# A change to a kernel

A Trainium2 kernel in raw Bass. Each change is traced through the code before it is run; then its result is given, and at the end why.

## The inputs

From the reference program:

~~~python
D_MODEL = 2048
BATCH = 1
SEQ = 256
DEPTH = 1
CHUNK = 64
EPS = 1e-6
RW_HEADS = 16
RW_HEAD_DIM = 64
RW_WIDTH = RW_HEADS * RW_HEAD_DIM
RW_DECAY_RANK = 64
RW_ICL_RANK = 64
RW_GATE_RANK = 160
RW_GN_EPS = 64e-5
RW_SPLITS = (RW_WIDTH, RW_WIDTH, RW_WIDTH, RW_DECAY_RANK, RW_ICL_RANK, RW_GATE_RANK)
RW_IN = 3 * RW_WIDTH + RW_DECAY_RANK + RW_ICL_RANK + RW_GATE_RANK
SA_HEADS = 16
SA_HEAD_DIM = 64
SA_WIDTH = SA_HEADS * SA_HEAD_DIM
SA_SCALE = SA_HEAD_DIM ** -0.5
KV_RANK = 256
IDX_HEADS = 8
IDX_DIM = 64
IDX_SCALE = (IDX_HEADS * IDX_DIM) ** -0.5
TOPK_MAX = 256
Q_BLOCK = 128
REL_BUCKETS = 32
REL_MAX_DIST = 1024
N_BRANCHES = 2
IN_SPLITS = (RW_IN, SA_WIDTH, KV_RANK, IDX_HEADS * IDX_DIM, IDX_DIM, IDX_HEADS, N_BRANCHES * D_MODEL)
IN_TOTAL = RW_IN + SA_WIDTH + KV_RANK + IDX_HEADS * IDX_DIM + IDX_DIM + IDX_HEADS + N_BRANCHES * D_MODEL
PEER_HEADS = 8
PEER_KEYS = 128
PEER_EXPERTS = PEER_KEYS * PEER_KEYS
PEER_QDIM = 256
PEER_HALF = PEER_QDIM // 2
def setup_inputs(seed=0):
    out = dict(first_inputs(seed))
    for name, value in second_inputs(seed + 1).items():
        if name != "x":
            out[name + "_2"] = value
    return out
def setup_inputs(seed=0):
    import zlib
    import numpy as np
    out = dict(_drawn_inputs(seed))
    spreads = {}
    factors = {'ln_x_w': 2.918,
     'kv_norm_g': 3.665,
     'a_out_norm_w_2': 4.53,
     'kv_norm_w_2': 4.888,
     'kv_f_bias_2': 2.699,
     'k_norm_w_2': 8.0,
     'b_norm_w_2': 4.749,
     'b_q_norm_w_2': 8.0,
     'b_out_norm_w_2': 6.084}
    for name, (base, spread) in spreads.items():
        noise = np.random.default_rng([zlib.crc32(name.encode()), seed]).standard_normal(out[name].shape)
        drawn = base * np.exp(spread * noise) if base else spread * noise
        out[name] = __import__('jax').numpy.asarray(drawn.astype(out[name].dtype))
    for name, factor in factors.items():
        out[name] = (out[name] * factor).astype(out[name].dtype)
    return out
~~~

## The kernel

This version passes the check below. Parts that the changes do not touch are left out, as marked.

~~~python
import math
import numpy as np
P = 128
T = 256
NT = T // P
D = 2048
KC = D // P
UNIT = 2048
SLOTS = 4
EPS = 1e-6
NEG = -1e30
TAKEN = -2e30
# ... lines 13 to 30 left out
PK = 128
# ... lines 32 to 50 left out
def constants():
# ... lines 52 to 61 left out
    c["anti"] = f(u + t == P - 1)
    c["tri"] = f(u <= t)
    c["ones"] = np.ones((P, P), np.float32)
    p, j, tt = np.meshgrid(np.arange(P), np.arange(8), np.arange(16), indexing="ij")
# ... lines 66 to 89 left out
def build(nc, dram, consts):
# ... lines 91 to 100 left out
    def S(name):
        if name not in sems:
            sems[name] = nc.alloc_semaphore(name)
        return sems[name]
# ... lines 105 to 122 left out
    PS = nc.alloc_psum_tensor("PS", (P, 8, 512), F32)
# ... lines 124 to 228 left out
            if ending:
                ending(j * 2 + c)
        if first:
            begin(eng, split, name, kc, skip)
        pairs = n // 2
        looped = pairs - 1 if last and n % 2 == 0 else pairs
        if looped > 1:
            with eng.Fori(0, looped) as j:
                one(j, 0)
                one(j, 1)
        elif looped == 1:
            one(0, 0)
            one(0, 1)
        if looped < pairs:
            one(pairs - 1, 0)
            one(pairs - 1, 1, False)
        if n % 2:
            one(pairs, 0, not last)
    def to(dst, off=0):
        def f_for(eng, is_act):
            def f(tt, bank, c, par):
                o = dst[:, tt, ds(c * 512 + off, 512)]
                return eng.copy(o, bank) if is_act else eng.tensor_copy(o, bank)
            return f
        return f_for
    HC = 512
    NH = 8
    RKV = sb("RKV", (P, 6 * NT * HC))
    zs_at = bump[0]
    zs = sb("zs", (P, NT, 288))
    oT = sb("oT", (P, 8, T))
    keep = bump[0]
    gates = scratch("gates_dram", (NT, P, 2 * D))
    bdram = scratch("bias_dram", (16, 512))
    part_of = lambda m: RKV[:, m * NT * HC:(m + 1) * NT * HC].rearrange("p (t c) -> p t c", t=NT)
    early, late, A1 = base, base + 3 * NT * HC * 4, bump[0]
    A2 = A1 + 20480
    def at_(off, name, shape, dt=F32):
        return over(name, shape, dt, A1 + off)
    wuk = over("wuk", (P, 2, RW), F32, early)
    kvr = over("kvr", (P, NT, 328), F32, early + 8192)
    kvg = over("kvg", (P, 256), F32, early + 8192 + 2624)
    bias = over("bias", (P, 4, 2, T), F32, late)
    limit = over("limit", (P, NT, T), F32, late + 8192)
    work = over("work", (P, 2, T), F32, late + 8192 + 2048)
    kT = over("kT", (P, 8, T), F32, x_at)
# ... lines 275 to 281 stand in the diff
    pT = at_(18432, "pT", (P, 4, P))
    wuv = at_(20480, "wuv", (P, 2, RW))
    relu = at_(28672, "relu", (P, 8, T))
    cn = at_(36864, "cn", (P, NT, 256))
    iqr = at_(38912, "iqr", (P, NT, 512))
    bline = at_(38912, "bline", (16, 512))
    iqT = at_(43008, "iqT", (P, 4, T))
    bucket = at_(43008, "bucket", (32, 512))
    cT = at_(47104, "cT", (P, 2, T))
    sqj = at_(47104, "sqj", (P, 256))
    qr1 = at_(49152, "qr1", (P, NT, 512))
    qr = (qr0, qr1)
    ikT = at_(53248, "ikT", (P, T))
    ik2 = at_(54272, "ik2", (P, NT, P))
    score = at_(55296, "score", (P, T))
    mixr = at_(36864, "mixr", (P, 512))
    prev = at_(38912, "prev", (P, NT, 512))
    prev_z = at_(38912, "prev_z", (P, NT, 288))
    EM = at_(0, "EM", (P, 4, 2, P))
    Ei = at_(4096, "Ei", (P, HC))
    Es = at_(6144, "Es", (P, HC))
    AT = at_(8192, "AT", (P, 4, 2, P))
    BK = at_(12288, "BK", (P, 4, 2, P))
    one1 = at_(8192, "one1", (P, NH, P))
    one2 = at_(12288, "one2", (P, NH, P))
    FT = at_(8192, "FT", (P, NCH, 4, HD))
    RWT = at_(12288, "RWT", (P, 4, P))
    En = at_(16384, "En", (P, HC))
    sg = at_(18432, "sg", (P, HC))
    WU = at_(16384, "WU", (P, NH, P))
    aa = at_(20480, "aa", (P, HC))
    k4 = at_(22528, "k4", (P, HC))
    kk = at_(24576, "kk", (P, HC))
    bb = at_(26624, "bb", (P, HC))
    TT = at_(28672, "TT", (P, NH, P))
    gst = at_(32768, "gst", (P, NT, 512))
    ST0 = at_(36864, "ST0", (P, 4, P))
    lwlb = at_(38912, "lwlb", (P, 2, HC))
    par = at_(43008, "par", (P, 3, HC))
    up = at_(49152, "up", (P, HC))
    gup1 = at_(51200, "gup1", (P, HC))
    gup2 = at_(53248, "gup2", (P, HC))
    zT = at_(55296, "zT", (P, NT, P))
    zgT = at_(56320, "zgT", (P, NT, P))
    zgT2 = at_(57344, "zgT2", (P, NT, P))
    small = A1 + 58368
    anti = over("anti", (P, P), F32, small)
    TC = over("TC", (P, NH, 16), F32, small)
    offm = over("offm", (P, P), F32, small + 512)
    blockm = over("blockm", (P, P), F32, small + 1024)
    i2 = over("i2", (P, HD), F32, small + 1536)
    PC = over("PC", (P, 4, NCH), F32, small + 1792)
    s8 = over("s8", (P, 8, NH), F32, small + 1856)
    iw = over("iw", (P, NT, 8), F32, small + 2112)
    iwr = over("iwr", (P, NT, 8), F32, small + 2176)
    relb = over("relb", (32, 16), F32, small + 2240)
    top8 = over("top8", (P, 8), F32, small + 2304)
    st = over("st", (P, 8), F32, small + 2336)
    dst_ = over("dst", (P, 4, 2), F32, small + 2368)
    assert small + 2400 <= hi_base, (small, hi_base)
    Lp = over("Lp", (P, 16, 16), F32, zs_at)
    Xs = over("Xs", (P, 8, 16), F32, zs_at + 1024)
    terms = over("terms", (P, 8, 16), F32, zs_at + 1536)
    LM = x[:].rearrange("p t d -> p (t d)").rearrange("p (h m c) -> p h m c", h=NH, m=4)
    mixed = at_(0, "mixed", (P, NT, D))
    ga = [at_(20480 + 4096 * i, f"ga{i}", (P, NT, 512)) for i in range(2)]
    mb = [at_(28672 + 4096 * i, f"mb{i}", (P, NT, 512)) for i in range(2)]
    Ld = scratch("L_dram", (NH, 8, 16, 16))
    Td = scratch("T_dram", (NH, 8, 16, 16))
    mixed_dram = scratch("mixed_dram", (NT, P, D))
    h3 = lambda ap: ap.rearrange("p (h c) -> p h c", h=NH)
    per_head = lambda i: s8[:, i, :].unsqueeze(2).broadcast_to((P, NH, HD))
    hs = [slice(h * HD, (h + 1) * HD) for h in range(NH)]
    half = lambda h: slice(64 * (h % 2), 64 * (h % 2) + 64)
    rows = [slice(CH * c, CH * c + CH) for c in range(NCH)]
    RB, RSTEP, LASTU, DSAU = 35.25, 12, 95, 36
    LMB = (3, 4, 6, 7)
    XBANK = ((3, 4), (5, 6), (7, 2), (3, 4))
    junk = at_(0, "junk", (P, D))
    def due(u, g, o):
        n = (u + g / 4 - RB - o) / RSTEP
        return [int(n)] if 0 <= n < 4 and n == int(n) else []
    def late_due(u, g, o, o3):
        return [n for n in due(u, g, o) if n < 3] + [n for n in due(u, g, o3) if n == 3]
    def state_of(n, c):
        return rkv_of(n)[1].rearrange("p (q k) -> p q k", q=4) if c % 2 else ST0[:]
    def rkv_of(n):
        hf, i = divmod(n, 2)
        return [part_of(3 * hf + k)[:, i, :] for k in range(3)]
    WIN, OUT = 76, 92
    WIDTH = {0: 328, 4: 288}
# ... lines 373 to 378 stand in the diff
            def bias_in(p):
                tt, j = tile_of(p)
                w = P * (tt + 1)
                if p >= 4:
                    sp.wait_ge(S("qk_read"), p - 3)
                sp.dma_start(bias[:, p % 4, :, 0:w],
                             bass.AP(bdram.tensor, 2 * j * 512 + P - P * tt, [[1, P], [512, 2], [1, w]]))\
                    .then_inc(S(f"bias_in{p % 4}"), 16)
            def mix_in(m):
                if m >= 5:
                    sp.wait_ge(S("scaled"), m - 4)
                n = WIDTH.get(m, 512)
                o = C_ZS if m == 4 else (m - 5) % 3 * RW + (m - 5) // 3 * HC
                sp.dma_start(mixr[:, 0:n], bcast("shift_mix", n, o)).then_inc(S("mixr"), 16)
            def half_row(name, hf):
                return dram[name].rearrange("(a n) -> a n", a=1)[:, hf * HC:(hf + 1) * HC]
            def ups(hf):
                if hf:
                    sp.wait_ge(S("up_ps"), 2)
                sp.dma_start(up[:], dram["up"][:, hf * HC:(hf + 1) * HC]).then_inc(S("up_in"), 16)
                sp.dma_start(gup2[32:33, :], half_row("w0", hf)).then_inc(S("up_in"), 16)
                sp.dma_start(gup2[64:65, :], half_row("a0", hf)).then_inc(S("up_in"), 16)
            def gups(hf):
                if hf:
                    sp.wait_ge(S("gt_ps"), 2)
                sp.dma_start(gup1[:], dram["gate_up"][0:P, hf * HC:(hf + 1) * HC]).then_inc(S("gup_in"), 16)
                sp.dma_start(gup2[0:32, :], dram["gate_up"][P:P + 32, hf * HC:(hf + 1) * HC]).then_inc(S("gup_in"), 16)
            def pars(hf):
                if hf:
                    sp.wait_ge(S("bonus"), 2)
                for k, name in enumerate(("k_k", "k_a", "r_k")):
                    sp.dma_start(par[:, k, :], half_row(name, hf).broadcast_to((P, HC))).then_inc(S("par_in"), 16)
            def lines(hf):
                if hf:
                    sp.wait_ge(S("y_done"), 2)
                else:
                    sp.wait_ge(S("mixed"), 7)
                for k, name in enumerate(("ln_x_w", "ln_x_b")):
                    sp.dma_start(lwlb[:, k, :], half_row(name, hf).broadcast_to((P, HC))).then_inc(S("ln_in"), 16)
            def steps_out(n):
                sp.wait_ge(S("LM_sb"), 8 * n + 8)
                for b in range(8):
                    r = slice(16 * b, 16 * b + 16)
                    sp.dma_start(Ld[:, b].rearrange("h s t -> s h t"), LM[r, :, 0, r]).then_inc(S("L_out"), 16)
            def gate_b(c):
# ... lines 424 to 452 left out
            tables = (((wuk[:], dram["w_uk"]),), ((wuv[:], dram["w_uv"]),),
                      ((limit[:].rearrange("p t s -> p (t s)"), consts["limit"]), (anti[:], consts["anti"])))
            for u in range(LASTU):
# ... lines 456 to 470 left out
                if u - 1 in PAIR and PAIR[u - 1] < 12:
                    bias_in(PAIR[u - 1] + 4)
# ... lines 473 to 501 left out
        def _(t):
# ... lines 503 to 535 left out
            def turn_c():
# ... lines 537 to 543 left out
                nc.tensor.matmul(PS[:, 4, T:T + 16], anti[:], iw[:].rearrange("p t h -> p (t h)"), start=True, stop=True)\
# ... lines 545 to 551 left out
                    for r in range(2):
                        m = nc.tensor.matmul(PS[:, b, (pr % 2) * T:(pr % 2 + 1) * T], wuk[:, r, pr * P:(pr + 1) * P],
                                             cT[:, r, :], start=(r == 0), stop=(r == 1))
                m.then_inc(S("kT_ps"), 1)
            def values(tt):
                t.wait_ge(S("kT_sb"), tt + 1)
                for hf in range(2):
                    for r in range(2):
                        m = nc.tensor.matmul(PS[:, 4 + 2 * tt + hf, :], cT[:, r, tt * P:(tt + 1) * P],
                                             wuv[:, r, hf * 512:(hf + 1) * 512], start=(r == 0), stop=(r == 1))
                m.then_inc(S("vv_ps"), 1)
            def turn_iq():
                t.wait_ge(S("iq_in"), 1)
                t.wait_ge(S("vv_sb"), 1)
                t.wait_ge(S("kT_sb"), 2)
                for tt in range(NT):
                    for k in range(4):
                        m = nc.tensor.matmul(PS[:, 3 + tt, k * P:(k + 1) * P], iqr[:, tt, k * P:(k + 1) * P], anti[:], start=True, stop=True)
                m.then_inc(S("iq_ps"), 1)
            def index(tt):
                t.wait_ge(S("iq_T"), 1)
                t.wait_ge(S("vv_sb"), 2)
                if tt:
                    t.wait_ge(S("idx_relu"), 1)
                w = P * (tt + 1)
                for h in range(8):
                    r = slice(64 * (h % 2), 64 * (h % 2) + 64)
                    at = h // 2 * w
                    bk = (3 if tt and h % 2 == 0 else 5 + (1 - tt) * (h % 2)) + at // 512
                    m = nc.tensor.matmul(PS[:, bk, at % 512:at % 512 + w], iqT[r, h // 2, tt * P:(tt + 1) * P],
                                         ikT[r, 0:w], start=True, stop=True)
                m.then_inc(S("idx_ps"), 1)
            def turn_q(i):
                t.wait_ge(S("q_in"), i + 1)
                if i == 0:
                    t.wait_ge(S("idx_relu"), 2)
                else:
                    t.wait_ge(S("qk_read"), 2)
                for tt in range(NT):
                    b = (7, 3)[tt] if i == 0 else 3 + tt
                    for k in range(4):
                        m = nc.tensor.matmul(PS[:, b, k * P:(k + 1) * P], qr[i][:, tt, k * P:(k + 1) * P], anti[:], start=True, stop=True)
                m.then_inc(S("q_ps"), 1)
            def qk(p):
                tt, j = tile_of(p)
                w = P * (tt + 1)
                if p == 0:
# ... lines 599 to 606 stand in the diff
                    r = slice(64 * e, 64 * e + 64)
                    m = nc.tensor.matmul(PS[:, 3 + e, 0:w], qT[r, j, tt * P:(tt + 1) * P], kT[r, j, 0:w], start=True, stop=True)
                m.then_inc(S("qk"), 1)
            def turn_p(p):
                tt, j = tile_of(p)
                t.wait_ge(S("pn"), p + 1)
                for e in range(2):
                    for k in range(tt + 1):
                        m = nc.tensor.transpose(PS[:, 5, (e * (tt + 1) + k) * P:(e * (tt + 1) + k + 1) * P],
                                                pn[:, e, k * P:(k + 1) * P], ident[:])
                m.then_inc(S("pT_ps"), 1)
            def pv(p):
# ... lines 619 to 637 stand in the diff
                for tt in range(NT):
                    cs = slice(tt * P, (tt + 1) * P)
                    nc.tensor.transpose(PS[:, 3, cs], zs[:, tt, 0:P], ident[:])
                    nc.tensor.transpose(PS[:, 3, 2 * P + tt * P:3 * P + tt * P], zs[:, tt, P:2 * P], ident[:])
                    m = nc.tensor.transpose(PS[0:32, 4, cs], zs[:, tt, 2 * P:288], ident[:])
                m.then_inc(S("z_ps"), 1)
            mm_ = nc.tensor.matmul
            def ups(n):
                hf, i = divmod(n, 2)
                b = 5 if n == 0 else 4
                t.wait_ge(S("z_T"), 1)
# ... lines 649 to 655 stand in the diff
                mm_(PS[:, 6, :], zgT2[32:33, 0, :], gup2[32:33, :], start=True, stop=False)
                mm_(PS[:, 6, :], zT[0:64, i, :], up[0:64, :], start=False, stop=True)
                mm_(PS[:, b, :], zgT2[64:65, 0, :], gup2[64:65, :], start=True, stop=False)
                mm_(PS[:, b, :], zT[64:P, i, :], up[64:P, :], start=False, stop=True).then_inc(S("up_ps"), 1)
            def sums(n):
                t.wait_ge(S("sig"), n + 1)
                t.wait_ge(S("a_sb"), n + 1)
                t.wait_ge(S("masks_in"), 64)
                if n == 0:
                    t.wait_ge(S("o_T"), 2)
                else:
                    t.wait_ge(S("ST_sb"), 4 * n)
                mm_(PS[:, 7, :], incl3[:, 1, :], sg[:], start=True, stop=True)
                mm_(PS[:, 4, :], incl3[:, 0, :], sg[:], start=True, stop=True)
                mm_(PS[:, 6, :], incl3[:, 2, :], sg[:], start=True, stop=True)
                for h in range(NH):
                    m = mm_(PS[half(h), 3, h // 2 * NCH:(h // 2 + 1) * NCH], sg[:, hs[h]], chunk[:], start=True, stop=True)
                m.then_inc(S("G_ps"), 1)
            def turns(n):
                t.wait_ge(S("prep"), n + 1)
                for q in range(4):
                    for k in range(4):
                        src = (EM[:, q, 0, :], Ei[:, q * P:(q + 1) * P], sg[:, q * P:(q + 1) * P], En[:, q * P:(q + 1) * P])[k]
                        col = (q % 2) * 256 + (k % 2) * P
                        m = nc.tensor.transpose(PS[:, 3 * (k // 2) + 3 + q // 2, col:col + P], src, ident[:])
                m.then_inc(S("turn_ps"), 1)
            def levels(n, hh):
                t.wait_ge(S("AT_sb"), n + 1)
                t.wait_ge(S("BK_sb"), n + 1)
                for h in hh:
                    if h >= 4:
                        t.wait_ge(S("LM_sb"), 8 * n + h - 3)
                    r, b = half(h), LMB[h % 4]
                    rhs = AT[r, h // 2].rearrange("p a c -> p (a c)")
                    mm_(PS[:, b, 0:256], BK[r, h // 2, 0, :], rhs, start=True, stop=True)
                    mm_(PS[:, b, 256:512], BK[r, h // 2, 1, :], rhs, start=True, stop=True).then_inc(S("LM_ps"), 1)
            def values_in(n):
                t.wait_ge(S("LM_sb"), 8 * n + 8)
                if n:
                    t.wait_ge(S("Y_sb"), n)
                for h in range(NH):
                    m = mm_(PS[:, 5, hs[h]], LM[:, h, 2, :], rkv_of(n)[2][:, hs[h]], start=True, stop=True)
                m.then_inc(S("MV_ps"), 1)
            def gates_up(n):
                hf, i = divmod(n, 2)
# ... lines 701 to 706 left out
            def first(n):
# ... lines 708 to 713 left out
                for h in range(NH):
                    m = mm_(PS[:, 3 + h // 4, h % 4 * P:(h % 4 + 1) * P].rearrange("p (a c) -> p a c", a=2), TT[:, h, :], EM[:, h // 2, :, half(h)], start=True, stop=True)
# ... lines 716 to 728 left out
            def states(n):
                t.wait_ge(S("W_a"), n + 1)
                t.wait_ge(S("W_v"), n + 1)
                for c, r in enumerate(rows):
                    for h in range(NH):
                        m = mm_(PS[half(h), (5, 6, 7, 3)[c], hs[h // 2]], WU[r, h, 0:HD], bb[r, hs[h]], start=True, stop=True)
                m.then_inc(S("F_ps"), 1)
            def inflow(n, c):
                r, v_ = rows[c], rkv_of(n)[2]
                zero = n % 2 == 0 and c == 0
                for h in range(NH):
                    o = PS[half(h), (7, 3)[c % 2], hs[h // 2]]
# ... lines 741 to 744 left out
            def reads(n):
                for h in range(NH):
                    o = PS[half(h), 4, h // 2 * P:(h // 2 + 1) * P]
# ... lines 748 to 755 left out
            def chain(n, c):
# ... lines 757 to 761 left out
                for h in range(NH):
                    if not zero:
                        m = mm_(PS[half(h), (7, 3)[c % 2], hs[h // 2]], FT[half(h), c, h // 2, :], state_of(n, c)[half(h), h // 2, half(h)],
# ... lines 765 to 770 left out
                for q in range(4):
                    if not zero:
                        m = mm_(PS[r, 5, q * P:(q + 1) * P], RWT[:, q, r], state_of(n, c)[:, q, :], start=False, stop=q == 3)
                if c == 3:
                    m.then_inc(S("Y_ps"), 1)
                else:
                    inflow(n, c + 1)
            def turn_y(n):
                hf, i = divmod(n, 2)
                t.wait_ge(S("y_done"), n + 1)
                for k in range(4):
                    m = nc.tensor.transpose(PS[:, (6, 7, 4, 7)[n], k * P:(k + 1) * P], rkv_of(n)[0][:, k * P:(k + 1) * P], ident[:])
                m.then_inc(S("ya_ps"), 1)
            def turn_x(c):
                t.wait_ge(S(f"x_in{c}"), 32 if c == 0 else 16)
                for tt in range(NT):
                    if c == 3:
                        t.wait_ge(S("x_lo"), tt + 1)
                    for k in range(4):
                        m = nc.tensor.transpose(PS[:, XBANK[c][tt], k * P:(k + 1) * P], x[:, tt, (4 * c + k) * P:(4 * c + k + 1) * P], ident[:])
                    m.then_inc(S("x_turn"), 1)
            def turn_mixed(c):
                t.wait_ge(S("mix_used"), c + 1)
                for tt in range(NT):
                    if c >= 2:
                        t.wait_ge(S("xm_lo"), 2 * (c - 2) + tt + 1)
                    for k in range(4):
                        m = nc.tensor.transpose(PS[:, 3 + 2 * (c % 2) + tt, k * P:(k + 1) * P], mixed[:, tt, (4 * c + k) * P:(4 * c + k + 1) * P], ident[:])
                    m.then_inc(S("xm_turn"), 1)
            for c in range(4):
                turn_x(c)
            for u in range(LASTU):
                b = u - 1
                if u >= WIN + 11 and (u - WIN) % 2:
                    turn_mixed((u - WIN - 11) // 2)
                if b == 0:
                    t.wait_ge(S("bucket_in"), 32)
                    t.wait_ge(S("x_lo"), 4)
                    nc.tensor.matmul(PS[0:16, 5, :], relb[:], bucket[:], start=True, stop=True).then_inc(S("bline_ps"), 1)
                if b == 5:
                    turn_c()
                if b in (6, 7):
                    keys(b - 6)
                if b in (8, 9):
                    values(b - 8)
                if b == 10:
# ... lines 817 to 839 stand in the diff
                    for n in due(u, g, 0):
                        ups(n)
                    for n in due(u, g, 1):
                        sums(n)
                    for n in due(u, g, 2.25):
                        turns(n)
                    for n in due(u, g, 2.75):
                        levels(n, range(4))
                    for n in due(u, g, 3.25):
                        levels(n, range(4, 8))
                    for n in due(u, g, 3.75):
                        values_in(n)
                    for n in late_due(u, g, 15.75, 12.5):
                        gates_up(n)
                    for n in due(u, g, 10.25):
                        first(n)
                    for n in due(u, g, 10.5):
                        second(n)
                    for n in due(u, g, 10.75):
                        third(n)
                    for n in due(u, g, 11):
                        states(n)
                    for n in due(u, g, 11.25):
                        reads(n)
                    if u == WIN + 1 and g < 3:
                        turn_y(g)
                    quarter(u, g)
        @block.scalar
        def _(a):
            hi = lambda u: split_hi(a, u // SLOTS, u % SLOTS)
            four = lambda b: PS[:, b, :].rearrange("p (k c) -> p k c", k=4)
            tile = lambda tt: slice(tt * P, (tt + 1) * P)
            def arrive(m, dst, name):
                n = WIDTH.get(m, 512)
                a.wait_ge(S("unit_used"), 4 * m + 4)
                if m == 0:
                    a.wait_ge(S("x_rstd"), 1)
                for tt in range(NT):
                    a.mul(dst[:, tt, 0:n], PS[:, bank(m, tt), 0:n], rstat[:, 4 + tt:5 + tt]).then_inc(S(f"psum_free{tt}"), 1)
                a.drain().then_inc(S(name), 1)
            def gate(m):
                c = m - 11
                a.wait_ge(S("unit_used"), 4 * m + 4)
                if c:
                    a.wait_ge(S("gate_out"), 16 * c)
                for tt in range(NT):
                    a.activation(gst[:, tt, :], PS[:, bank(m, tt), :], ACT.Sigmoid, scale=rstat[:, 4 + tt:5 + tt])\
                        .then_inc(S(f"psum_free{tt}"), 1)
                a.drain().then_inc(S("gate_sb"), 1)
            def squares():
                for tt in range(NT):
                    a.activation(sqj[:], kvr[:, tt, 0:256], ACT.Square, accum_out=st[:, tt:tt + 1])
                    a.drain()
                a.activation(st[:, 2:4], st[:, 0:2], ACT.Sqrt, bias=EPS, scale=1.0 / 256).then_inc(S("c_sq"), 1)
            def relus(tt):
                w = P * (tt + 1)
                a.wait_ge(S("idx_ps"), tt + 1)
                if tt:
                    a.wait_ge(S("scored"), 1)
                    for b in range(4):
                        h0 = b // 2 + 4 * (b % 2)
                        a.activation(relu[:, h0:h0 + 3:2, :], PS[:, 3 + b, :].rearrange("p (k c) -> p k c", k=2), ACT.Relu)
                else:
                    for b in range(2):
                        a.activation(relu[:, b:8:2, 0:w], four(5 + b), ACT.Relu)
                a.drain().then_inc(S("idx_relu"), 1)
            def exps(p):
                w = P * (tile_of(p)[0] + 1)
                a.wait_ge(S("dsa_max"), p + 1)
                for e in range(2):
                    a.activation(prob[:, e, 0:w], prob[:, e, 0:w], ACT.Exp, bias=dst_[:, 1, e:e + 1], accum_out=dst_[:, 2, e:e + 1])
                a.drain().then_inc(S("dsa_exp"), 1)
            def turned_p(p):
                n = 2 * (tile_of(p)[0] + 1)
                a.wait_ge(S("pT_ps"), p + 1)
# ... lines 915 to 926 stand in the diff
                else:
                    a.wait_ge(S("ch_ps"), 4 * n + c - n // 2)
                if c == 0:
                    a.wait_ge(S("K_zero"), n + 1)
                if c == 1 and n == 0:
                    a.wait_ge(S("ST0_zero"), 1)
                for e in range(2):
                    r = half(e)
                    a.copy(state_of(n, c + 1)[r, :, r], PS[r, (7, 3)[c % 2], 0:256].rearrange("p (q k) -> p q k", q=4))
                a.drain().then_inc(S("ST_sb"), 1)
            def sigmoids(n):
                a.wait_ge(S("up_ps"), n + 1)
                a.activation(sg[:], PS[:, 6, :], ACT.Sigmoid).then_inc(S("sig"), 1)
                a.activation(aa[:], PS[:, 5 if n == 0 else 4, :], ACT.Sigmoid)
                a.drain().then_inc(S("a_sb"), 1)
            def powers(n):
                a.wait_ge(S("G_ps"), n + 1)
                a.activation(Ei[:], PS[:, 7, :], ACT.Exp, scale=-DECAY)
                a.activation(En[:], PS[:, 7, :], ACT.Exp, scale=DECAY)
                a.activation(EM[:, :, 0, :], four(4), ACT.Exp, scale=-DECAY)
                a.activation(Es[:], PS[:, 6, :], ACT.Exp, scale=-DECAY)
                a.activation(PC[:], PS[:, 3, 0:16].rearrange("p (q c) -> p q c", q=4), ACT.Exp, scale=-DECAY)
                a.drain().then_inc(S("exps"), 1)
            def copy4(n, dst, b, ready, done):
                a.wait_ge(S(ready), n + 1)
                a.copy(dst[:, 0:4], four(b)).then_inc(S(done), 1)
            def turned_y(n):
                hf, i = divmod(n, 2)
                a.wait_ge(S("ya_ps"), n + 1)
                a.copy(hi_x[:, 8 + 4 * hf:12 + 4 * hf, tile(i)], four((6, 7, 4, 7)[n])).then_inc(S("ya_hi"), 1)
            def turned_mixed(c):
                if c >= 2:
                    a.wait_ge(S("unit_used"), WIN + 13 + c)
                for tt in range(NT):
                    a.wait_ge(S("xm_turn"), 2 * c + tt + 1)
                    a.copy(hi_x[:, 4 * c:4 * c + 4, tile(tt)], four(3 + 2 * (c % 2) + tt)).then_inc(S("xm_hi"), 1)
            def first_chunk(c):
                for tt in range(NT):
                    a.wait_ge(S("x_T"), 2 * c + tt + 1)
                    a.copy(hi_x[:, 4 * c:4 * c + 4, tile(tt)], xT[:, 4 * c:4 * c + 4, tile(tt)]).then_inc(S("x_hi"), 1)
            def first_squares(tt):
                if tt == 0:
                    for c in range(4):
                        a.wait_ge(S(f"x_in{c}"), 32 if c == 0 else 16)
                a.activation(junk[:], x[:, tt, :], ACT.Square, accum_out=rstat[:, tt:tt + 1])
# ... lines 972 to 982 left out
            for U in range(1, LASTU + 1):
                u = U - 1
                m, q = divmod(u, SLOTS)
                if u == 0:
                    a.wait_ge(S("bline_ps"), 1)
                    a.copy(bline[:], PS[0:16, 5, :]).then_inc(S("bline"), 1)
                if q == 3 and u < WIN:
                    if m == 0:
                        arrive(m, kvr, "kv_in")
                        squares()
                    elif m == 1:
                        a.wait_ge(S("bline_out"), 16)
                        arrive(m, iqr, "iq_in")
                    elif m <= 3:
                        arrive(m, qr[m - 2], "q_in")
                    elif m <= 10:
                        arrive(m, zs if m == 4 else part_of(m - 5), "rkv_in")
                    else:
                        gate(m)
                if u == 5:
                    a.wait_ge(S("c_ps"), 1)
                    a.copy(cT[:, 0, :].rearrange("p (t c) -> p t c", t=NT), four(3)[:, 0:3:2])
                    a.copy(cT[:, 1, :].rearrange("p (t c) -> p t c", t=NT), four(3)[:, 1:4:2])
                    a.copy(ikT[:], PS[:, 4, 0:T])
                    a.copy(iwr[:].rearrange("p t h -> p (t h)"), PS[:, 4, T:T + 16])
                    a.drain().then_inc(S("c_T"), 1)
                if u in (6, 7):
                    i = u - 6
                    a.wait_ge(S("kT_ps"), i + 1)
                    for b in range(2):
                        a.copy(kT[:, 4 * i + 2 * b:4 * i + 2 * b + 2, :], PS[:, (5, 6, 7, 3)[2 * i + b], :].rearrange("p (k c) -> p k c", k=2))
                    a.drain().then_inc(S("kT_sb"), 1)
                if u in (8, 9):
                    a.wait_ge(S("vv_ps"), u - 7)
                    a.copy(vv[:, u - 8, :], PS[:, 4 + 2 * (u - 8):6 + 2 * (u - 8), :].rearrange("p b c -> p (b c)"))
                    a.drain().then_inc(S("vv_sb"), 1)
                if u == 10:
                    a.wait_ge(S("iq_ps"), 1)
                    for tt in range(NT):
                        a.copy(iqT[:, :, tile(tt)], four(3 + tt))
                    a.drain().then_inc(S("iq_T"), 1)
                if u == 11:
                    relus(0)
                if u in (13, 17):
                    i = (u - 13) // 4
                    a.wait_ge(S("q_ps"), i + 1)
# ... lines 1029 to 1040 stand in the diff
                    a.copy(zgT[:], PS[:, 3, 256:512].rearrange("p (t c) -> p t c", t=NT))
                    a.copy(zgT2[0:32], PS[0:32, 4, 0:256].rearrange("p (t c) -> p t c", t=NT))
                    a.drain().then_inc(S("z_T"), 1)
                if u >= WIN + 11 and (u - WIN) % 2:
                    turned_mixed((u - WIN - 11) // 2)
                if u + 3 < OUT + 5:
                    hi(u + 3)
                if u == 12:
# ... lines 1049 to 1054 stand in the diff
                    a.activation(zs[:, :, 128:288], zs[:, :, 128:288], ACT.Sigmoid)
                    a.drain().then_inc(S("z_act"), 1)
                if u in (73, 74):
                    if u == 73:
                        a.wait_ge(S("unit_used"), 74)
                        a.wait_ge(S("o_T"), 2)
                    k = slice(4 * (u - 73), 4 * (u - 73) + 4)
                    a.copy(hi_x[:, k], oT[:, k]).then_inc(S("o_hi"), 1)
# ... lines 1063 to 1070 stand in the diff
                    for c in range(NCH):
                        for n in due(U, g, 11.5 + c / 4):
                            state(n, c)
                    for n in due(U, g, -2.75):
                        a.wait_ge(S("kk_ss"), n + 1)
                        a.activation(s8[:, 1, :], s8[:, 0, :], ACT.Sqrt).then_inc(S("kk_norm"), 1)
                    for n in due(U, g, 0.25):
                        sigmoids(n)
                    for n in due(U, g, 1.25):
                        powers(n)
                    for n in due(U, g, 2.5):
                        a.wait_ge(S("turn_ps"), n + 1)
                        for b in range(2):
                            a.copy(AT[:, 2 * b:2 * b + 2], PS[:, 3 + b, :].rearrange("p (q a c) -> p q a c", q=2, a=2))
                        a.drain().then_inc(S("AT_sb"), 1)
                    for n in due(U, g, 4):
                        a.wait_ge(S("MV_ps"), n + 1)
                        a.copy(EM[:, :, 1, :], four(5)).then_inc(S("MV_sb"), 1)
                    for n in due(U, g, 10.5):
                        copy4(n, one1, 3, "one_ps", "one_a")
                    for n in due(U, g, 11):
                        copy4(n, WU, 3, "W_ps", "W_a")
                    for n in due(U, g, 12.5):
                        a.wait_ge(S("Y_ps"), n + 1)
                        a.copy(rkv_of(n)[1], PS[:, 5, :]).then_inc(S("Y_sb"), 1)
                    for n in late_due(U, g, 16, 13):
                        a.wait_ge(S("gn_var"), n + 1)
                        a.activation(s8[:, 6, :], s8[:, 5, :], ACT.Sqrt, bias=GN_EPS, scale=1.0 / HD).then_inc(S("gn_std"), 1)
                    if U == WIN + 1 and g:
                        turned_y(g - 1)
            a.wait_ge(S("gate_out"), 128)
            for c in range(2):
                a.wait_ge(S(f"mb_out{c}"), 32)
        @block.gpsimd
        def _(g):
            def shift(m):
                src = zs if m == 4 else part_of(m - 5)
                if m == 4:
                    g.wait_ge(S("iq_T"), 1)
                else:
                    g.wait_ge(S("mixed"), m - 4)
                pv_ = prev_z if m == 4 else prev
                g.memset(pv_[0:1, 0, :], 0.0).then_inc(S("prev_zero"), 1)
                g.wait_ge(S("rkv_in"), m - 3)
                g.dma_start(pv_[1:P].rearrange("p t c -> p (t c)"), src[0:P - 1].rearrange("p t c -> p (t c)")).then_inc(S("prev_in"), 16)
                g.dma_start(pv_[0:1, 1, :], src[P - 1:P, 0, :]).then_inc(S("prev_in"), 16)
# ... lines 1117 to 1169 left out
        def _(v):
# ... lines 1171 to 1211 left out
            def maxima(p):
# ... lines 1213 to 1217 left out
                v.drain().then_inc(S("qk_read"), 1)
# ... lines 1219 to 1428 left out
            for U in range(1, LASTU + 1):
                u = U - 1
# ... lines 1431 to 1433 left out
                if u in PAIR:
                    maxima(PAIR[u])
# ... lines 1436 to 1446 left out
                if u in PAIR:
                    scale_p(PAIR[u])
# ... lines 1449 to 1454 left out
                if u == 74:
                    v.wait_ge(S("o_hi"), 2)
                    v.tensor_tensor(lo_x[:, 0:8], oT[:], hi_x[:, 0:8].bitcast(F32), ALU.subtract)
                    v.drain().then_inc(S("o_lo"), 1)
                for g in range(4):
                    if (U, g) == (WIN + 9, 2):
                        turned_y(3)
                    for n in due(U, g, -3):
                        keys_norm(n, 0)
                    for n in due(U, g, -2.5):
                        keys_norm(n, 1)
                    for n in due(U, g, 0.5):
                        rates(n)
                    for n in due(U, g, 1.5):
                        prepare(n)
                    for n in due(U, g, 2):
                        ends(n)
                    for n in due(U, g, 2.5):
                        turned_k(n)
                    for n in due(U, g, 3):
                        masked(n, range(4))
                    for n in due(U, g, 3.5):
                        masked(n, range(4, 8))
                    for n in due(U, g, 4):
                        bonus(n)
                    for n in late_due(U, g, 15.75, 12.75):
                        center(n)
                    for n in late_due(U, g, 16.25, 13.25):
                        finish(n)
                    for n in due(U, g, 5.25):
                        off_block(n)
                    for k in range(3):
                        for n in due(U, g, 6 + k / 4):
                            solve(n, k)
                    for n in due(U, g, 10):
                        spread(n)
                    for n in due(U, g, 10.5):
                        copy4(n, one1, 4, "one_ps", "one_v")
                    for n in due(U, g, 10.75):
# ... lines 1494 to 1500 left out
                    for n in due(U, g, 11):
                        copy4(n, WU, 4, "W_ps", "W_v")
                    for n in due(U, g, 11.25):
                        moves(n)
                    if U == WIN + 1 and g:
# ... lines 1506 to 2182 left out
        tt, cs = k // 4, slice(k % 4 * 512, k % 4 * 512 + 512)
# ... lines 2184 to 2195 left out
        for tt in range(NT):
# ... lines 2197 to 2240 left out
    bank = lambda m, tt: (2 * m + tt) % 3
# ... lines 2242 to 2244 left out
    with nc.Block() as block:
# ... lines 2246 to 2260 left out
        def _(t):
# ... lines 2262 to 2312 left out
            def weights(n):
# ... lines 2314 to 2317 left out
                for l in range(LEV):
                    half = 1 << l
                    late = lambda ap: ap.rearrange("p (b z) -> p b z", z=2 * half)[:, :, half:2 * half]
# ... lines 2321 to 3125 left out
def layout(inputs):
# ... lines 3127 to 3132 left out
    vv = a["peer_v"][0].reshape(PK, PK, D).transpose(1, 0, 2)
    kv = a["kv_w_2"]
    parts = [*(dense_units(m) for m in w_in), dense_units(a["w_branch_dsa"][0]), dense_units(a["w_branch_rwkv"][0]),
             dense_units(a["w_out"][0]), dense_units(a["w_peer_query"][0]), u[:PK // 2], vv[:PK // 2], u[PK // 2:], vv[PK // 2:]]
# ... lines 3137 to 3178 left out
~~~

## The check

Each version is built for the chip and then run in the instruction-level simulator with its race detector on. The run must end, and the outputs must be finite and agree with the reference within bounds. A version can fail by a data race, a semaphore race, a deadlock, NaN or inf, wrong values, a read of memory that it has not written, or a refusal by the build. The simulator fills memory that was never written with NaN and refuses most reads of bytes that still belong to an earlier tile.

## Change 1, to the kernel above

~~~diff
--- before.py
+++ after.py
@@ -275,7 +275,6 @@
     vv = over("vv", (P, NT, RW), F32, x_at + 8192)
     qT = at_(0, "qT", (P, 8, T))
     qr0 = at_(8192, "qr0", (P, NT, 512))
-    oo = qr0[:].rearrange("p t c -> p (t c)")
     pen = at_(12288, "pen", (P, NT, T))
     prob = at_(14336, "prob", (P, 2, T))
     pn = at_(16384, "pn", (P, 2, T))
@@ -373,6 +372,7 @@
     PAIR = {15: 0, 16: 1, **{16 + p: p for p in range(2, 10)}, **{17 + p: p for p in range(10, 16)}}
     bank = lambda m, tt: (2 * m + tt) % 3
     tile_of = lambda p: divmod(p, 8)
+    mid_unit = lambda b: b < 30
     with nc.Block() as block:
         @block.sync
         def _(sp):
@@ -599,8 +599,6 @@
                     t.wait_ge(S("q_T"), 1)
                 if j == 4 and tt == 0:
                     t.wait_ge(S("q_T"), 2)
-                if p == 10:
-                    t.wait_ge(S("o_T"), 1)
                 if p:
                     t.wait_ge(S("qk_read"), p)
                 for e in range(2):
@@ -619,19 +617,13 @@
                 tt, j = tile_of(p)
                 t.wait_ge(S("pT_sb"), p + 1)
                 if p == 8:
-                    t.wait_ge(S("oo"), 1)
-                for e in range(2):
-                    h = 2 * j + e
-                    for k in range(tt + 1):
-                        m = nc.tensor.matmul(PS[:, 6 + h // 8, (h % 8) * 64:(h % 8 + 1) * 64], pT[:, e * (tt + 1) + k, :],
-                                             vv[:, k, h * 64:(h + 1) * 64], start=(k == 0), stop=(k == tt))
+                    t.wait_ge(S("o_T"), 1)
+                for k in range(tt + 1):
+                    for e in range(2):
+                        h = 2 * j + e
+                        m = nc.tensor.matmul(PS[half(e), 6 + j // 4, (j % 4) * P:(j % 4 + 1) * P], vv[:, k, h * 64:(h + 1) * 64],
+                                             pT[:, e * (tt + 1) + k, :], start=(k == 0), stop=(k == tt))
                 m.then_inc(S("pv"), 1)
-            def turn_o(tt):
-                t.wait_ge(S("oo"), tt + 1)
-                t.wait_ge(S("qk_read"), (10, 16)[tt])
-                for k in range(8):
-                    m = nc.tensor.matmul(PS[:, 3 + k // 4, (k % 4) * P:(k % 4 + 1) * P], oo[:, k * P:(k + 1) * P], anti[:], start=True, stop=True)
-                m.then_inc(S("o_ps"), 1)
             def turn_z():
                 t.wait_ge(S("z_act"), 1)
                 t.wait_ge(S("qk_read"), 16)
@@ -649,7 +641,7 @@
                 t.wait_ge(S("up_in"), 48 * (hf + 1))
                 t.wait_ge(S("one_row"), 1)
                 if n == 0:
-                    t.wait_ge(S("oo"), 2)
+                    t.wait_ge(S("o_T"), 2)
                 else:
                     t.wait_ge(S("F_sb"), n)
                     t.wait_ge(S("RW_sb"), n)
@@ -817,23 +809,23 @@
                     turn_iq()
                 if b in (11, 12):
                     index(b - 11)
-                if b - 2 in PAIR:
+                if b - 2 in PAIR and not mid_unit(b - 2):
                     pv(PAIR[b - 2])
-                if b - 1 in PAIR:
+                if b - 1 in PAIR and not mid_unit(b - 1):
                     turn_p(PAIR[b - 1])
                 if b in (13, 17):
                     turn_q((b - 13) // 4)
-                if b == 26:
-                    turn_o(0)
                 if b in PAIR:
                     qk(PAIR[b])
                 if b == 33:
                     turn_z()
                 for g in range(4):
+                    if g == 2 and b - 2 in PAIR and mid_unit(b - 2):
+                        pv(PAIR[b - 2])
+                    if g == 2 and b - 1 in PAIR and mid_unit(b - 1):
+                        turn_p(PAIR[b - 1])
                     if (u, g) == (WIN + 9, 1):
                         turn_y(3)
-                    if (u, g) == (35, 2):
-                        turn_o(1)
                     for c in range(NCH):
                         for n in due(u, g, 11.5 + c / 4):
                             chain(n, c)
@@ -915,12 +907,7 @@
                 a.copy(pT[:, 0:n, :], PS[:, 5, 0:n * P].rearrange("p (k c) -> p k c", c=P)).then_inc(S("pT_sb"), 1)
             def out_o(tt):
                 a.wait_ge(S("pv"), 8 * tt + 8)
-                if tt:
-                    a.wait_ge(S("o_ps"), 1)
-                a.copy(oo, PS[:, 6:8, :].rearrange("p b c -> p (b c)")).then_inc(S("oo"), 1)
-            def turned_o(tt):
-                a.wait_ge(S("o_ps"), tt + 1)
-                a.copy(oT[:, :, tile(tt)], PS[:, 3:5, :].rearrange("p b (k c) -> p (b k) c", k=4)).then_inc(S("o_T"), 1)
+                a.copy(oT[:, :, tile(tt)], PS[:, 6:8, :].rearrange("p b (k c) -> p (b k) c", k=4)[:, :, ::-1]).then_inc(S("o_T"), 1)
             def state(n, c):
                 if n % 2 == 0 and c == 0:
                     a.wait_ge(S("bb_used"), n + n // 2 + 1)
@@ -1029,12 +1016,10 @@
                     for tt in range(NT):
                         a.mul(qT[:, 4 * i:4 * i + 4, tile(tt)], four(((7, 3), (3, 4))[i][tt]), SA_SCALE)
                     a.drain().then_inc(S("q_T"), 1)
-                if u - 1 in PAIR:
+                if u - 1 in PAIR and not mid_unit(u - 1):
                     turned_p(PAIR[u - 1])
-                if u in (25, 34):
-                    out_o((u - 25) // 9)
-                if u == 26:
-                    turned_o(0)
+                if u == 34:
+                    out_o(1)
                 if u == 33:
                     a.wait_ge(S("z_ps"), 1)
                     a.copy(zT[:], PS[:, 3, 0:256].rearrange("p (t c) -> p t c", t=NT))
@@ -1049,6 +1034,10 @@
                     relus(1)
                 if u in PAIR:
                     exps(PAIR[u])
+                if u - 1 in PAIR and mid_unit(u - 1):
+                    turned_p(PAIR[u - 1])
+                if u == 25:
+                    out_o(0)
                 if u == 23:
                     a.wait_ge(S("mixed"), 1)
                     a.activation(zs[:, :, 0:64], zs[:, :, 0:64], ACT.Tanh)
@@ -1063,8 +1052,6 @@
                 for g in range(4):
                     if (U, g) == (WIN + 9, 2):
                         turned_y(3)
-                    if (U, g) == (35, 3):
-                        turned_o(1)
                     for n in due(U, g, 11.5):
                         a.wait_ge(S("RW_ps"), n + 1)
                         a.copy(RWT[:], four(4)).then_inc(S("RW_sb"), 1)
~~~

### Trace

1. The diff, in order.
- Hunk 1: alias `oo` over `qr0` is gone.
- Hunk 2: `mid_unit = lambda b: b < 30` is added.
- Hunk 3: `qk(10)` loses its wait on `o_T` 1 (banks 3, 4).
- Hunk 4: `pv` swaps operands. Its output is now [64 dims, 128 queries] in `PS[half(e), 6 + j // 4, ...]`, and p == 8 waits `o_T` 1. `turn_o` and its waits on `oo` and `qk_read` 10/16 go.
- Hunk 5: `ups(0)` waits `o_T` 2 in place of `oo` 2.
- Hunk 6 (PE): for units below 30, `pv` and `turn_p` move from the unit head to g == 2. The `turn_o` calls go.
- Hunk 7: `out_o` copies banks 6:8 straight to `oT`, reversing the last dim, and increments `o_T`. `turned_o` goes, with its wait `o_ps`.
- Hunk 8 (ACT): `turned_p` at the unit head only if not mid. `out_o(1)` stays at u 34.
- Hunk 9 (ACT): mid `turned_p` goes after `exps`, and `out_o(0)` at u 25 follows it.
- Hunk 10: `turned_o(1)` call removed.

2. Values of the new `pv`. `pT` holds keys on partitions and queries on the free dim. `vv[:, k, h*64:(h+1)*64]` is [128, 64], so lhsT.T @ rhs gives [64, 128] on partitions 0-63 or 64-127. For p = 5, j = 5, the output is bank 7, columns 128:256. `out_o` merges (b k) to k = 5, so `oT[:, 5]` holds heads 10 and 11 in its two halves, as the old transpose of `oo` columns 640:768 gave. The query axis was reversed by `anti`; `[:, :, ::-1]` reverses it inside each 128 tile. The values match.

3. Accumulation flags for tt = 1. The order is k0e0, k0e1, k1e0, k1e1. `start` at e = 0 clears bank bits on quadrants 0, 1 and at e = 1 on quadrants 2, 3. The Trainium skill's PSUM page states that groups in different quadrants of a bank are independent, and earlier j columns are already complete. No partial sum is lost.

4. The reversed read is an ACT read of fp32 PSUM with step -1. Offsets are whole elements and dim 0 stays the partition, so the printed operand rules hold. How the slicing helper treats `::-1` is not printed; nothing is concluded from that.

5. The schedule from `PAIR`: p 0, 1 at 15, 16; p 2..9 at 18..25; p 10..15 at 27..32. On PE, b = u - 1; `turn_p(p)` falls at unit+1 and `pv(p)` at unit+2. `mid_unit` is true through unit 29 (p = 12) and false from unit 30 (p = 13).

6. First trips, b = 16 and 17. At b = 16, `turn_p(0)` is at g 2. At b = 17, g 2 runs `pv(0)` then `turn_p(1)`. `pv(0)` waits `pT_sb` 1, so bank 5 is already read when `turn_p(1)` writes it. `turned_p(1)` waits `pT_ps` 2, after `pv(0)` on PE; matmuls complete in program order, so `pT` is free. These chains hold while `pv(p-1)` precedes `turn_p(p)`.

7. Middle: tile 0's evacuation. `pv(7)` runs at b = 25, g 2, giving `pv` 8. ACT u = 25 runs `exps(9)`, `turned_p(8)`, `out_o(0)`. `turned_p(8)` needs `turn_p(8)`, at b = 25 g 2, which follows `pv(7)`; no cycle. `pv(8)`, at b = 26, waits `o_T` 1, so banks 6 and 7 are not overwritten early. `qk(10)` no longer competes with an output turn in banks 3 and 4, so its removed wait had nothing left to guard.

8. Boundary, b = 31 (PE u = 32). At the head, `b - 2 in PAIR and not mid_unit(b - 2)` tests 29: false, so `pv(12)` is skipped. `b - 1 in PAIR and not mid_unit(b - 1)` tests 30: true, so `turn_p(13)` runs. Then `qk(14)`. At g == 2, `mid_unit(29)` is true and `pv(12)` runs. The order is therefore `turn_p(13)`, then `pv(12)`, inverted against step 6. Does any line still guard `pT`?

9. `turned_p(13)` is at ACT u = 31: unit 30 is not mid, so it is at the head, after `arrive(7)`. `arrive(7)` waits `unit_used` 32, which ends before PE u = 32. `turned_p` waits only `a.wait_ge(S("pT_ps"), p + 1)`, here 14, and the next line copies bank 5 into `pT`. `pT_ps` 14 is raised by `turn_p(13)` ahead of `pv(12)`. No wait on `pv` stands between. `pv(12)` waits `pT_sb` 13, already met by `turned_p(12)`. So the ACT write of `pT` (pair 13) and the PE read of `pT` by `pv(12)` are unordered, with two quarters of PE work giving ACT time to overwrite first. The semaphore then stands at 14, which also satisfies `>= 13`, so nothing detects the swap.

10. Bank 5 at the same place. `turned_p(12)` is at ACT u = 30 after `exps(13)`, so `dsa_exp` 14 does not imply its read is done. `turn_p(13)` waits only `pn` 14 and precedes the `pv(12)` wait on `pT_sb` 13. Whether `scale_p` waits on more is left out, so this second pair stays possible; step 9 does not depend on it.

11. Last trips. At b = 32, `pv(13)` then `turn_p(14)` both stand at the head, in the sound order. `pv(15)` at b = 34 gives `pv` 16 and `out_o(1)` at ACT u 34 gives `o_T` 2. `ups(0)` at u = 35, g = 1 waits that before writing bank 6, and `sums(0)` waits it as well before bank 7. No hang appears: `turned_p(12)` needs only PE u = 31, g 2.

12. Weighing. The operand swap and reversal are coherent. The unit 29/30 hand-over leaves `pT` written by `turned_p(13)` with no order against `pv(12)`, on every schedule; the bank 5 pair may be reported even earlier. Wrong values could follow, but the race detector should meet the unordered access first. The forecast is a data race.

Verdict before the run: it fails with a data race (chance of passing: 5 in 100).

### Result

The version failed with a data race.

~~~text
PsumBankConflict: PSUM bank conflict (core 0): PE WRITE(PS) and the earlier Activation READ(PS) both use PSUM bank 3, partitions 0-31, and nothing orders them: the earlier instruction is Activation instruction #89 and engine PE is only synchronized with Activation instructions through #88.
Prior Instruction I-4692 : ACT Activation wait:S[q_ps]>=2 out=[dt.float32@qT_82_set+1024:[[2048, 128], [256, 4], [1, 128]]] in=[dt.float32@PS_set+1536:[[4096, 128], [1, 512]], 0, 0.125, 0] func=ActivationFunctionType.Identity 
Current Instruction I-1140 :  PE Matmult wait:S[qk_read]>=2 out=[dt.float32@PS_set+1536:[[4096, 128], [1, 128]]] in=[dt.float32@kT_80_set+512:[[2048, 64], [1, 128]], dt.float32@qT_82_set+512:[[2048, 64], [1, 128]]] start_tensor_calc=True stop_tensor_calc=True tile_size=(64, 128) tile_position=(0, 0) 
~~~

## Trying a fix

The trace missed this fault. `PS_set+1536` is bank 3. The Activation read is the `q_T` copy at `u` 17: it waits `q_ps` 2 and writes `qT` from +1024. The PE write has `kT` and `qT` at +512, so it is `qk(2)`, at `b == 18`; its wait `qk_read` 2 covers the Vector reads only. `q_T` 2 is not awaited before j == 4. Formerly `pv(1)` stood ahead of `qk(2)` and waited `pT_sb` 2, raised by `turned_p(1)` after that copy. Moving `pv` to `g == 2` removed this order. A repair must make `qk(2)`, the first later writer of banks 3 and 4, wait for `q_T` 2. The same kind of slip stands at `b == 31`, as steps 8 to 10 say: `turn_p(13)` passes `pv(12)`. Choosing the place of `pv` by `mid_unit(b - 1)` keeps the two together.

~~~diff
--- before.py
+++ after.py
@@ -598,5 +598,5 @@
                 if p == 0:
                     t.wait_ge(S("q_T"), 1)
-                if j == 4 and tt == 0:
+                if p == 2:
                     t.wait_ge(S("q_T"), 2)
                 if p:
@@ -810,5 +810,5 @@
                 if b in (11, 12):
                     index(b - 11)
-                if b - 2 in PAIR and not mid_unit(b - 2):
+                if b - 2 in PAIR and not mid_unit(b - 1):
                     pv(PAIR[b - 2])
                 if b - 1 in PAIR and not mid_unit(b - 1):
@@ -821,5 +821,5 @@
                     turn_z()
                 for g in range(4):
-                    if g == 2 and b - 2 in PAIR and mid_unit(b - 2):
+                    if g == 2 and b - 2 in PAIR and mid_unit(b - 1):
                         pv(PAIR[b - 2])
                     if g == 2 and b - 1 in PAIR and mid_unit(b - 1):
~~~

The drain behind `q_T` 2 follows both copies, so banks 3 and 4 are free for `qk(2)`, and `qk(4)` inherits the wait. `turn_q(1)` precedes it on PE, so no cycle arises. At `b == 31`, `pv(12)` now precedes `turn_p(13)`, which orders both `pT` and bank 5. Its `pT_sb` 13 comes from `turn_p(12)` one unit earlier. The remaining risk is another order that the moved calls gave, such as reuse of `pn` by the left-out `scale_p`. A pass is more likely than not. Chance of passing: 80 in 100.

The patched version passed the check.

The pass shows that the three hunks together satisfy the check; no chip ran them. The `q_T` wait cures the reported fault; like the order before the change, it holds `qk(2)` until both query copies of `u` 17 are done. That a repair "must" wait for `q_T` 2 was too strict: a wait for `pT_sb` 2 ahead of `qk(2)`, as `pv(1)` had it, would give the same order. No run tested the `pv` hunks alone; they move only `pv(12)` back to the unit head. The forecast's "Its `pT_sb` 13 comes from `turn_p(12)`" is false: ACT's `turned_p(12)` raises it, after `turn_p(12)` on PE.

## Why change 1 failed

The deciding rule, in the message and in the Trainium skill's PSUM page, is that two engines on one bank and quadrant need an order. Before the change a wait inside `pv(1)` gave it, though that wait was there for `pT`. By that page a chip would be harmed too: an overlap raises `PSUM_COLLISION` and colliding readers mostly get wrong data.

The trace in hindsight. The forecast was right, but by a wrong cause: step 9 decided it with `pT` at b == 31, while the run stopped on bank 3 at b == 18. Step 12 is false in "the race detector should meet the unordered access first", which means `pT` or bank 5. Step 6 stopped at b == 17, one unit short, and no step listed `pT_sb` as a wait that left the front of `qk`.

Step 9's second fault follows from printed lines, though no run reported it: `turned_p(13)` can overwrite `pT` before `pv(12)`. The patched version lacks it: both calls test `mid_unit(b - 1)`, so `pv(12)` then `turn_p(13)` stand at the head of b == 31. Step 10's bank 5 doubt rested on left-out `scale_p`; the results do not settle it for the failing version.

To carry over. When a block with a semaphore wait moves later on its queue, list the instructions it used to precede and check whether each relied on that wait for bytes or for a PSUM bank, here `qk(2)` on the `pT_sb` wait inside `pv(1)`. Where a switch picks the positions of two blocks by unit and one relies on its place behind the other, let both switch at the same current unit, or give that order by a wait.
